# A change to a kernel

A Trainium2 kernel in Tile for eight cores. Each change is traced through the code before it is run; then its result is given, and at the end why.

## The inputs

From the reference program:

~~~python
D_MODEL = 2048
BATCH = 1
SEQ = 256
DEPTH = 2
PLE_DIM = 256
MIX_WIDTH = D_MODEL
DN_WIDTH = MIX_WIDTH // 2
HG_WIDTH = MIX_WIDTH - DN_WIDTH
DN_HEAD_DIM = 128
DN_HEADS = DN_WIDTH // DN_HEAD_DIM
HG_HEAD_DIM = 128
HG_HEADS = HG_WIDTH // HG_HEAD_DIM
CONV_WIDTH = 4
DN_CHUNK = 64
HG_CHUNK = 64
NORM_EPS = 1e-6
L2_EPS = 1e-6
SPLITS = (3 * DN_WIDTH, DN_WIDTH, DN_HEADS, DN_HEADS, HG_WIDTH, HG_WIDTH, HG_WIDTH, HG_WIDTH)
IN_WIDTH = sum(SPLITS)
kernel_name = "hybrid_gdn_hgrn2_parallel_heads"
_drawn_inputs = setup_float32
def setup_float32(seed: int = 0) -> dict:
    key = jax.random.key(0)
    ks = jax.random.split(key, 16)
    f32 = jnp.float32
    x = jax.random.normal(ks[0], (BATCH, SEQ, D_MODEL), f32)
    p = jax.random.normal(ks[1], (DEPTH, BATCH, SEQ, PLE_DIM), f32)
    norm_w = 1.0 + 0.02 * jax.random.normal(ks[2], (DEPTH, D_MODEL), f32)
    w_in = jax.random.normal(ks[3], (DEPTH, D_MODEL, IN_WIDTH), f32) * D_MODEL ** -0.5
    dn_conv_w = jax.random.normal(ks[4], (DEPTH, CONV_WIDTH, 3 * DN_WIDTH), f32) * CONV_WIDTH ** -0.5
    dn_A_log = jnp.log(jax.random.uniform(ks[5], (DEPTH, DN_HEADS), f32, 1.0, 16.0))
    dt = jnp.exp(jax.random.uniform(ks[6], (DEPTH, DN_HEADS), f32, np.log(1e-3), np.log(1e-1)))
    dn_dt_bias = dt + jnp.log(-jnp.expm1(-dt))
    dn_norm_w = 1.0 + 0.02 * jax.random.normal(ks[7], (DEPTH, DN_HEAD_DIM), f32)
    hg_lb_logits = 0.5 * jax.random.normal(ks[8], (DEPTH, HG_WIDTH), f32)
    hg_norm_w = 1.0 + 0.02 * jax.random.normal(ks[9], (DEPTH, HG_HEAD_DIM), f32)
    w_out = jax.random.normal(ks[10], (DEPTH, MIX_WIDTH, D_MODEL), f32) * MIX_WIDTH ** -0.5
    w_ple_up = jax.random.normal(ks[11], (DEPTH, PLE_DIM, D_MODEL), f32) * PLE_DIM ** -0.5
    w_ple_gate = jax.random.normal(ks[12], (DEPTH, D_MODEL, D_MODEL), f32) * D_MODEL ** -0.5
    final_norm_w = 1.0 + 0.02 * jax.random.normal(ks[13], (D_MODEL,), f32)
    return {"x": x, "p": p, "norm_w": norm_w, "w_in": w_in, "dn_conv_w": dn_conv_w,
            "dn_A_log": dn_A_log, "dn_dt_bias": dn_dt_bias, "dn_norm_w": dn_norm_w,
            "hg_lb_logits": hg_lb_logits, "hg_norm_w": hg_norm_w, "w_out": w_out,
            "w_ple_up": w_ple_up, "w_ple_gate": w_ple_gate, "final_norm_w": final_norm_w}
def setup_float32(seed=0):
    import zlib
    import numpy as np
    out = dict(_drawn_inputs(seed))
    spreads = {}
    factors = {'norm_w': 2.826,
     'dn_norm_w': 6.296,
     'hg_lb_logits': 3.452,
     'hg_norm_w': 6.043,
     'final_norm_w': 2.774}
    for name, (base, spread) in spreads.items():
        noise = np.random.default_rng([zlib.crc32(name.encode()), seed]).standard_normal(out[name].shape)
        drawn = base * np.exp(spread * noise) if base else spread * noise
        out[name] = __import__('jax').numpy.asarray(drawn.astype(out[name].dtype))
    for name, factor in factors.items():
        out[name] = (out[name] * factor).astype(out[name].dtype)
    return out
def setup_inputs():
    return {k: jnp.asarray(v).astype(jnp.bfloat16) for k, v in setup_float32(0).items()}
~~~

## The kernel

This version passes the check below. Parts that the changes do not touch are left out, as marked.

~~~python
from concourse import mybir
import concourse.bass as bass
import contextlib
F32 = mybir.dt.float32
BF = mybir.dt.bfloat16
I32 = mybir.dt.int32
ALU = mybir.AluOpType
ACT = mybir.ActivationFunctionType
ALL = ("core_a", "core_b", "hbm")
GROUPS = [list(range(8))]
EPS = 1e-6
SYNC = mybir.DependencyInfo(mybir.DependencyClass.Sync, mybir.DependencyReason.DATA)
# ... lines 13 to 22 left out
OFF = {"q": 0, "k": 1024, "v": 2048, "z": 3072, "hq": 4112, "hf": 5136, "hi": 6160, "hz": 7184}
LAT = 0.19
ET = mybir.EngineType
class Ev:
    def __init__(self, t=None):
        self.t = t
# ... lines 29 to 31 left out
class Sched:
# ... lines 33 to 36 left out
    def add(self, gen, prio=5, t=0.0):
# ... lines 38 to 59 left out
    def run(self):
        while self.threads:
            moved = True
            while moved:
                moved = False
                for th in list(self.threads):
# ... lines 66 to 86 left out
                    elif r[0] == "go":
# ... lines 88 to 92 left out
            cand = []
            for th in self.threads:
                if th.req[0] in self.clk:
                    s = self.start(th)
                    if s is not None:
                        cand.append((s, th.prio, th))
            assert cand, "schedule is stuck " + str([(t_.gen.__name__, t_.gen.gi_frame.f_lineno, t_.t, t_.req if t_.req[0] != "w" else "w") for t_ in self.threads])
            s0, _, first = min(cand, key=lambda c: (c[0], c[1]))
            e0 = first.req[0]
            s, _, th = min((c for c in cand if c[2].req[0] == e0 and c[0] <= s0 + (0.2 if e0 == "P" else 0.2)), key=lambda c: (c[1], c[0]))
            tok = None
            if len(th.req) > 2 and th.req[2] is not None:
                tok = Ev()
                self.rings[th.req[2]][1].append(tok)
            self.clk[e0] = s + th.req[1]
            th.t = s + th.req[1] + (th.req[3] if len(th.req) > 3 else LAT)
            self.step(th, tok)
def kernel(tc, ins, outs):
    nc = tc.nc
    ins = {k_: v_[tuple(slice(None) for _ in v_.shape)] for k_, v_ in ins.items()}
    with contextlib.ExitStack() as es:
        es.enter_context(
            tc.manual_schedule(
                engines={ET.PE, ET.Activation, ET.DVE, ET.Pool}
            )
        )
        build(tc, nc, ins, outs[0], es)
def build(tc, nc, ins, out, es):
    V, S, G, T = nc.vector, nc.scalar, nc.gpsimd, nc.tensor
    cst = es.enter_context(tc.sbuf_pool(name="cst", bufs=1))
    wp = es.enter_context(tc.sbuf_pool(name="wp", bufs=1))
    sb = es.enter_context(tc.sbuf_pool(name="sb", bufs=1))
    wk = es.enter_context(tc.sbuf_pool(name="wk", bufs=1))
    w2 = es.enter_context(tc.sbuf_pool(name="w2", bufs=2))
    pm = es.enter_context(tc.psum_pool(name="pm", bufs=1))
    pc = es.enter_context(tc.psum_pool(name="pc", bufs=2))
    pi = es.enter_context(tc.psum_pool(name="pi", bufs=2))
    pg = es.enter_context(tc.psum_pool(name="pg", bufs=2))
    sch = Sched({"mm": 4, "c": 2, "i": 2, "g": 2})
    acc = [pm.tile([128, 2, 256], F32, name=f"acc{b}") for b in range(2)]
    n_acc = [0]
    def mm_slot():
        i = n_acc[0]
        n_acc[0] += 1
        return acc[i % 2][:, (i // 2) % 2, :]
    S.preload_act_table_set("natural_log_exp_and_others")
    vec = sb.tile([48, 128], BF, name="vec")
    nc.sync.dma_start(out=vec[0:16, :], in_=ins["norm_w"][0].rearrange("(k p) -> k p", p=128))
    xs = sb.tile([128, 2, 2048], BF, name="xs", tag="b8a")
    x_ap = ins["x"][0].rearrange("(t p) d -> p t d", p=128)
    for t in range(2):
        nc.scalar.dma_start(out=xs[:, t, :], in_=x_ap[:, t, :])
    nc.sync.dma_start(out=vec[42:44, :], in_=ins["dn_norm_w"])
    nc.sync.dma_start(out=vec[44:46, :], in_=ins["hg_norm_w"])
    nc.sync.dma_start(out=vec[46:48, :], in_=ins["hg_lb_logits"])
    pid = nc.sync.partition_id()
# ... lines 149 to 155 stand in the diff
            W[l][nm] = wp.tile([128, 16, 144 if nm == "hf" else 128], BF, name=f"w{nm}{l}", tag=f"w{nm}")
        dst = W[l][nm][:, ks, 0:128]
        return nc.sync.dma_start(out=dst, in_=win[l][:, ks, bass.ds(pid * 128 + OFF[nm], 128)])
    def load_ba(l):
        return nc.sync.dma_start(out=W[l]["hf"][:, :, 128:144], in_=win[l][:, :, 4096:4112])
    def load_wide(which, l):
        src = ins["w_out" if which == "wo" else "w_ple_gate"]
        t_ = wp.tile([128, 16, 256], BF, name=f"{which}{l}", tag=which)
        (wo if which == "wo" else wg)[l] = t_
        return nc.sync.dma_start(out=t_[:], in_=src[l].rearrange("(k p) n -> p k n", p=128))
    pin = sb.tile([128, 2, 2, 256], BF, name="pin")
    def load_p(l):
        a = nc.sync.dma_start(out=pin[:, l, :, :], in_=ins["p"][l, 0].rearrange("(t p) d -> p t d", p=128))
        wu[l] = wp.tile([128, 2, 256], BF, name=f"wu{l}")
        b = nc.sync.dma_start(out=wu[l][:], in_=ins["w_ple_up"][l].rearrange("(k p) n -> p k n", p=128))
        return [a, b]
    def after(dmas, what):
        for d in dmas:
            tc.add_manual_dep(d.ins, what.ins.name, SYNC, reason="bulk load behind exchange")
    load_block(0, "k")
    nc.sync.dma_start(
        out=vec[16:40, :].unsqueeze(1),
        in_=ins["dn_conv_w"].rearrange("l t (c h d) -> (l t c) h d", c=3, d=128)[:, bass.ds(pid, 1), :],
    )
    nc.sync.dma_start(
        out=vec[40:42, :],
        in_=ins["norm_w"][1].rearrange("(k p) -> k p", p=128)[bass.ds(pid * 2, 2), :],
    )
    sc_in = sb.tile([128, 2, 2], BF, name="sc_in")
    nc.sync.dma_start(out=sc_in[:, 0, :], in_=ins["dn_A_log"].rearrange("l h -> h l").to_broadcast([128, 2]))
    nc.sync.dma_start(out=sc_in[:, 1, :], in_=ins["dn_dt_bias"].rearrange("l h -> h l").to_broadcast([128, 2]))
    xo = sb.tile([128, 2, 256], BF, name="xo")
    for nm in ("hf", "hq", "v", "q", "hi", "hz", "z"):
        load_block(0, nm)
        if nm == "hf":
            load_ba(0)
        if nm == "hq":
            nc.sync.dma_start(out=xo[:], in_=x_ap[:, :, bass.ds(pid * 256, 256)])
            load_p(0)
    load_wide("wo", 0)
    load_wide("wg", 0)
    load_block(1, "k")
    load_block(1, "hf")
    load_ba(1)
    fnw = sb.tile([128, 256], BF, name="fnw")
    ARR0 = {"k": 8.6, "hf": 12.5, "hq": 15.4, "v": 19.5, "q": 22.4, "hi": 25.3, "hz": 28.2, "z": 31.2}
    cc_ = cst.tile([128, 4], F32, name="cc_")
    V.memset(cc_[:, 0:1], 1.0)
    V.memset(cc_[:, 1:2], EPS)
    V.memset(cc_[:, 2:3], 128.0 * EPS * EPS)
    one_c, eps_c, epsq_c = cc_[:, 0:1], cc_[:, 1:2], cc_[:, 2:3]
    ones_bf = cst.tile([128, 128], BF, name="ones_bf")
    V.memset(ones_bf[:], 1.0)
    ones_f = cst.tile([128, 128], F32, name="ones_f")
    V.memset(ones_f[:], 1.0)
    o16_b = cst.tile([128, 128], BF, name="o16_b")
# ... lines 212 to 233 left out
    for nm in ("k", "q", "v"):
# ... lines 235 to 237 left out
    ss0 = sb.tile([128, 2], F32, name="ss0")
    sqj = sb.tile([128, 2048], BF, name="sqj", tag="Am")
    hT0 = sb.tile([128, 16, 256], BF, name="hT0", tag="b8b")
    nw0 = cst.tile([128, 16], F32, name="nw0")
    rcol0 = sb.tile([128, 2], F32, name="rcol0")
    ssh = sb.tile([128, 2, 2], F32, name="ssh")
    dgr = sb.tile([128, 2, 128], BF, name="dgr")
    ev_xn = [Ev(), Ev()]
    ge = sb.tile([128, 8, 128], BF, name="ge", tag="Qx")
# ... lines 247 to 254 left out
    h_in = sb.tile([128, 2, 256], F32, name="h_0")
    pT = sb.tile([128, 2, 2, 256], BF, name="pT")
    vpid = nc.vector.partition_id()
    ev_diag, ev_lm, ev_cm, ev_sc, ev_h0 = [Ev(), Ev()], Ev(), Ev(), Ev(), Ev()
    ev_hT = [Ev() for _ in range(4)]
# ... lines 260 to 266 left out
        tok = yield ("P", cost, tag)
# ... lines 268 to 277 left out
        tok = yield ("P", 0.1, "i")
# ... lines 279 to 283 left out
    def t_sq(t):
# ... lines 285 to 288 left out
        yield ("go", t_sqv(t, t0), 0)
        yield ("at", t0)
        yield ("A", 1.05)
        S.activation(sqj[:, 0:1024], xs[:, t, 0:1024], ACT.Square, accum_out=ssh[:, t, 0:1])
# ... lines 293 to 296 left out
        S.activation(rcol0[:, t : t + 1], ss0[:, t : t + 1], ACT.Ln, scale=1.0 / 2048, bias=eps_c)
        yield ("A", 0.1)
        S.activation(rcol0[:, t : t + 1], rcol0[:, t : t + 1], ACT.Exp, scale=-0.5)
# ... lines 300 to 304 left out
    ev_ss = [Ev(), Ev()]
    ev_rs0 = Ev()
    def t_sqv(t, t0):
# ... lines 308 to 311 left out
        V.scalar_tensor_tensor(
            sqj[:, 1024:2048], xs[:, t, 1024:2048], 1.0, xs[:, t, 1024:2048], op0=ALU.mult, op1=ALU.mult,
            accum_out=ssh[:, t, 1:2],
        )
        yield ("f", ev_ss[t])
    def t_xpose(t, q):
        yield ("w", ev_xn[t])
        pool, tag = ((pi, "i"), (pg, "g"))[q % 2]
        tok = yield ("P", 0.43, tag)
# ... lines 321 to 325 left out
        if q == 1 or (q == 3 and t == 0):
            for j in range(4):
                yield ("A", 0.25, None, 0.0)
                S.activation(
                    hT0[:, 4 * q + j, t * 128 : (t + 1) * 128], tp[:, j, :], ACT.Copy, scale=nw0[:, 4 * q + j : 4 * q + j + 1]
# ... lines 331 to 341 left out
    def t_vc():
        yield ("at", 8.8)
        tok = yield ("P", 0.1, "c")
# ... lines 345 to 355 left out
        yield ("go", t_diag3(), 12)
        yield ("go", t_diag2(), 4)
        yield ("go", t_lb(), 9)
    def t_diag2():
        for i in (0, 3, 6, 9, 2, 5, 8, 11):
            yield ("A", 0.29, None, 0.0)
            S.activation(diag[:, i, :], idb, ACT.Copy, scale=vc[:, 16 + i : 17 + i])
# ... lines 363 to 368 left out
    def t_lm():
# ... lines 370 to 374 left out
        V.tensor_tensor(lm[:, 0:7, :], ge[:, 0:7, :], ge[:, 1:8, :], op=ALU.subtract)
# ... lines 376 to 405 left out
    def t_lb():
# ... lines 407 to 410 left out
        V.tensor_scalar(lbt[:, 1:3], vc[:, 46:48], lbt[:, 0:1], None, op0=ALU.subtract)
# ... lines 412 to 422 left out
        tok = yield ("P", 0.3, "c")
# ... lines 424 to 428 left out
    def t_res():
        yield ("at", 21.0)
        for c in range(2):
# ... lines 432 to 436 left out
            S.activation(h_in[:, c, :], tp[:], ACT.Copy)
# ... lines 438 to 440 left out
    def layer(l):
        w = W[l]
        E = {}
        def ev(n):
            return E.setdefault(n, Ev())
        if l == 0:
# ... lines 447 to 449 left out
            E["rbc"] = E["rcol"] = Ev(0.0)
            h = h_in
            kgroups = [(list(range(4 * q, 4 * q + 4)), ev_hT[q]) for q in range(4)]
        else:
            evx = X["evx"]
            hk = [evx[:, :, k // 2, (k % 2) * 128 : (k % 2) * 128 + 128] for k in range(16)]
            hkt = [[hk[k][:, t, :] for t in range(2)] for k in range(16)]
            rbc = sb.tile([128, 256], F32, name="rbc1")
            rcol = sb.tile([128, 2], F32, name="rcol1")
            h = X["hn"]
        korder = list(range(16))
        evyb = sb.tile([128, 8, 256], BF, name=f"evyb{l}", tag="evyb")
        evya = sb.tile([128, 2, 8, 128], BF, name=f"evya{l}", tag="evya")
        evh = [sb.tile([128, 8, 256], BF, name=f"evh{l}{c}", tag=f"evh{c}") for c in range(2)]
# ... lines 464 to 471 left out
        else:
            X["open_a"] = open_a
        trig = {}
        def send(cc, slot, dst, src, key, delay=2.9, repeat="R p f -> S p R f"):
            inc = cc.remote_dma_broadcast_einops(dst, src, remote_sem=cc.sems[slot], repeat=repeat)
            trig[key] = cc.last_trigger
# ... lines 478 to 480 left out
        def part(nm, ps, ks, begin, end, skip=1, tt=None):
            n = 2 if tt is None else 3
            for i, k in enumerate(ks):
                if i % n == 0 and (i or skip):
                    last = i + n >= len(ks) and end
                    yield ("P", 0.225 if nm == "hf" else 0.2, None, LAT if last else 0.0)
# ... lines 487 to 491 left out
        def t_proj():
            blocks = ["k", "hf", "hq", "v", "q", "hi", "hz", "z"]
            for nm in blocks:
                if l == 0:
                    yield ("at", ARR0[nm])
                else:
                    yield ("w", X["arr"][nm])
                if l == 1 and nm in ("k", "hf"):
                    if nm == "k":
                        yield ("go", t_first("k"), 4)
                    else:
                        yield ("go", t_first("hf"), 5)
                        yield ("w", ev("first"))
                    continue
                if nm in ("hf", "hi"):
                    tok = yield ("P", 0.26, "c" if nm == "hf" else "mm", 0.0)
                    ps = hf_tile() if nm == "hf" else mm_slot().rearrange("p (a b) -> p a b", a=2)
                    yield from part(nm, ps, korder, True, True, 0, 0)
                    yield from part(nm, ps, korder, True, True, 1, 1)
                    yield ("go", (t_f if nm == "hf" else t_i)(ps, tok), PR[nm])
# ... lines 512 to 523 left out
                yield ("go", consume(nm, ps, tok), PR[nm])
            yield ("f", ev("proj"))
        def t_first(nm):
            yield ("w", X["x0"])
            if nm == "hf":
# ... lines 529 to 534 left out
            yield ("w", X["x1"])
            yield from part(nm, ps, korder, True, True, 1, 1)
            if nm == "k":
                yield ("go", consume("k", ps, tok), PR["k"])
            else:
                yield ("f", ev("first"))
                yield ("go", t_f(ps, tok), PR["hf"])
        PR = {"k": 1, "ba": 1, "q": 3, "hf": 2, "hi": 3, "hq": 2, "v": 3, "hz": 4, "z": 4}
        def consume(nm, ps, tok):
            if nm in ("k", "q", "v"):
                return t_conv(nm, ps, tok)
            if nm == "hq":
                return t_hq(ps, tok)
            return t_z(nm, ps, tok)
        def sigm(src, nm, tok=None, out=None):
            e = wk.tile([128, 256], F32, name=f"e_{nm}")
            yield ("A", 0.3)
            S.activation(e[:], src, ACT.Exp, scale=-1.0)
# ... lines 553 to 559 left out
            S.activation(out, e[:], ACT.Exp, scale=-1.0)
# ... lines 561 to 568 left out
        def t_conv(nm, ps, tok):
            xpad = xpads[nm]
            yield ("w", ev("rbc"))
            if l == 0:
                yield ("A", 0.3)
                S.activation(xpad[:, 3:259], ps[:], ACT.Copy)
# ... lines 575 to 591 left out
            if nm == "v":
# ... lines 593 to 597 left out
                for t in range(2):
                    yield ("A", 0.18, None, 0.0 if t == 0 else LAT)
                    S.activation(vt[:, t, :], vtp[:, t, :], ACT.Copy, scale=bcol[:, t : t + 1])
# ... lines 601 to 603 left out
            if nm == "q":
# ... lines 605 to 615 left out
                S.activation(sq[:], x_[:], ACT.Square, scale=0.128)
# ... lines 617 to 620 left out
            S.activation(sq[:], x_[:], ACT.Square)
# ... lines 622 to 626 left out
            S.activation(e[:], ssp[:], ACT.Ln, scale=1.0, bias=eps_c)
# ... lines 628 to 630 left out
            S.activation(r_[:], e[:], ACT.Exp, scale=-0.5)
# ... lines 632 to 637 left out
        def t_ba(ps, tok):
# ... lines 639 to 650 left out
            yield ("go", t_beta(), 1)
            yield from t_decay()
        def t_rms():
            yield ("w", X["b"])
            tok = yield ("P", 0.25, "g")
            rps = pg.tile([128, 258], F32, name="rps", tag="g")
            for t in range(2):
                T.matmul(
                    rps[:, 256 + t : 257 + t], X["evb"][:, t * 128 : (t + 1) * 128], o16_b[:, 0:1],
                    start=True, stop=True,
                )
            T.matmul(rps[:, 0:256], o16_b[:], X["evb"][:], start=True, stop=True)
            yield ("A", 0.1)
            S.activation(rcol[:], rps[:, 256:258], ACT.Ln, scale=1.0 / 2048, bias=eps_c)
            yield ("A", 0.36)
            S.activation(rbc[:], rps[:, 0:256], ACT.Ln, scale=1.0 / 2048, bias=eps_c)
            yield ("f", tok)
            yield ("A", 0.31, None, 0.0)
            S.activation(rbc[:], rbc[:], ACT.Exp, scale=-0.5)
            yield ("A", 0.1)
            S.activation(rcol[:], rcol[:], ACT.Exp, scale=-0.5)
            yield ("f", ev("rbc"), ev("rcol"))
        def t_beta():
            be = wk.tile([128, 2], F32, name="be")
            yield ("A", 0.1)
            S.activation(be[:], bac[:, :, 0], ACT.Exp, scale=-1.0)
# ... lines 677 to 681 left out
            S.activation(bcol[:], be[:], ACT.Exp, scale=-1.0)
# ... lines 683 to 697 left out
        def t_decay():
# ... lines 699 to 708 left out
            S.activation(ab[:], ab[:], ACT.Exp, scale=-1.0)
# ... lines 710 to 717 left out
            V.tensor_tensor(gh[:, 1, :], ab[:], gh[:, 0, :], op=ALU.subtract)
# ... lines 719 to 739 left out
            V.tensor_scalar(De[:, 0:256], sp[:, 0:256], scol[:, 0:1], 0.0, op0=ALU.subtract, op1=ALU.max)
            yield ("V", 0.2)
            V.tensor_scalar(De[:, 256:384], sp[:, 128:256], scol[:, 1:2], 0.0, op0=ALU.subtract, op1=ALU.max)
            yield ("f", tok)
            yield ("A", 0.5)
            S.activation(Dc[:], De[:], ACT.Exp, scale=nexpA[:, l : l + 1])
# ... lines 746 to 752 left out
        def t_at():
# ... lines 754 to 763 left out
            for t in range(2):
                yield ("go", t_inv(t), 0)
# ... lines 766 to 772 left out
        def t_inv(t):
            BT = wk.tile([128, 7, 128], BF, name=f"BT{t}")
            yield ("go", t_bt(t, BT), 0)
# ... lines 776 to 784 left out
            XY = w2.tile([128, 2, 128], BF, name=f"XY{t}")
            yield ("V", 0.14, None, 0.0)
            V.tensor_tensor(XY[:, 1, :], idb, BT[:, 0, :], op=ALU.add)
            yield ("A", 0.16)
            S.activation(XY[:, 0, :], tps[:], ACT.Copy)
            yield ("f", tok)
            for i in range(1, 7):
# ... lines 792 to 795 left out
                T.matmul(tps[:], BT[:, i, :], XY[:, 0, :], start=True, stop=True)
# ... lines 797 to 802 left out
                T.matmul(ups[:, 1, :], Tm[:], XY[:, 1, :], start=True, stop=True)
                if i < 6:
                    T.matmul(ups[:, 0, :], XY[:, 1, :], Tm[:], start=True, stop=True)
                nXY = w2.tile([128, 2, 128], BF, name=f"XY{t}")
                lo = 0 if i < 6 else 1
                yield ("A", 0.28 if i < 6 else 0.16)
                S.activation(nXY[:, lo:2, :], ups[:, lo:2, :], ACT.Copy)
                XY = nXY
                yield ("f", tok)
            Xf[t] = XY
            yield ("f", ev(f"X{t}"))
# ... lines 814 to 817 left out
        hq = wk.tile([128, 2, 128], BF, name="hq")
        EK = sb.tile([128, 2, 2, 8, 128], BF, name="EK", tag="b8a")
        EE, Kx = EK[:, 0], EK[:, 1]
        Qx = sb.tile([128, 2, 8, 128], BF, name="Qx", tag="Qx")
        Am = sb.tile([128, 2, 8, 128], BF, name="Am", tag="Am")
# ... lines 823 to 825 left out
        def t_f(ps, tok):
            yield ("go", t_ba(ps, tok2 := Ev()), 1)
            if l == 0:
                yield ("A", 0.3)
                S.activation(ef[:], ps[:, :, 0:128], ACT.Exp, scale=-1.0)
            else:
                yield ("w", ev("nrc"))
                for t in range(2):
                    yield ("A", 0.18, None, 0.0 if t == 0 else LAT)
                    S.activation(ef[:, t, :], ps[:, t, 0:128], ACT.Exp, scale=nrc[:, t : t + 1])
# ... lines 836 to 838 left out
        def t_i(ps, tok):
            if l == 0:
                yield ("A", 0.3)
                S.activation(hv[:], ps[:], ACT.Copy)
            else:
                yield ("w", ev("rcol"))
                for t in range(2):
                    yield ("A", 0.18, None, 0.0 if t == 0 else LAT)
                    S.activation(hv[:, t, :], ps[:, t, :], ACT.Copy, scale=rcol[:, t : t + 1])
# ... lines 848 to 856 left out
        def t_hf():
# ... lines 858 to 864 left out
            S.activation(sgf[:], l1[:], ACT.Exp, scale=-1.0)
# ... lines 866 to 868 left out
            if l == 1:
# ... lines 870 to 875 left out
                V.tensor_tensor(nh[:], l1[:], l2[:], op=ALU.subtract)
# ... lines 877 to 880 left out
            for t in range(2):
                for half in range(2):
                    yield ("go", t_ep(t, half), 2)
# ... lines 884 to 888 left out
            if l == 0:
                S.activation(hkk[:], ktp[:], ACT.Copy)
            else:
                S.activation(hkk[:], ktp[:], ACT.Copy, scale=lbp[:, 0:1])
            yield ("f", tok, ev("hkk"))
        def t_ep(t, half):
# ... lines 895 to 900 left out
            S.activation(EE[:, t, half * 4 : half * 4 + 4, :], ep[:], ACT.Exp, scale=-1.0)
            yield ("f", tok)
            left[f"E{t}"] -= 1
            if left[f"E{t}"] == 0:
                yield ("f", ev(f"E{t}"))
                yield ("go", t_qx(t), 2)
# ... lines 907 to 913 left out
        def t_hq(ps, tok):
# ... lines 915 to 922 left out
            yield from sigm(hqs[:], "hq", None, sg[:])
            yield ("V", 0.34)
            V.tensor_tensor(hq[:].rearrange("p t n -> p (t n)"), hqs[:], sg[:], op=ALU.mult)
            if l == 0:
                yield ("f", tok)
            yield ("f", ev("hq"))
        def t_qx(t):
            yield ("w", ev("hq"))
            yield ("V", 0.6)
            V.tensor_tensor(
                Qx[:, t], EE[:, t], hq[:, t, :].unsqueeze(1).to_broadcast([128, 8, 128]), op=ALU.mult
            )
            yield ("f", ev(f"Q{t}"))
        def t_am(t, half):
# ... lines 937 to 942 left out
            else:
# ... lines 944 to 946 left out
                T.matmul(ap_[:, 3, :], hkk[:, t, :], hq[:, t, :], start=True, stop=True)
# ... lines 948 to 952 left out
        def t_ax():
            yield ("w", ev("K0"), ev("Q1"))
            tok = yield ("P", 0.07, "g")
            xp_ = pg.tile([128, 128], F32, name="xp_", tag="g")
            T.matmul(xp_[:], Kx[:, 0, 4, :], Qx[:, 1, 7, :], start=True, stop=True)
            yield ("A", 0.16)
            S.activation(Ax[:], xp_[:], ACT.Copy)
            yield ("f", tok, ev("ax"))
        def t_oh():
            yield ("w", ev("am00"), ev("am01"), ev("am10"), ev("am11"), ev("ax"), ev("hv"))
            tok = yield ("P", 0.55, "g")
            oh = pg.tile([128, 256], F32, name="oh", tag="g")
            for i in range(8):
                T.matmul(oh[:, 0:128], hv[:, 0, :], Am[:, 0, i, :], start=i == 0, stop=i == 7)
            yield ("P", 0.6)
            for i in range(8):
                T.matmul(oh[:, 128:256], hv[:, 1, :], Am[:, 1, i, :], start=i == 0, stop=False)
            T.matmul(oh[:, 128:256], hv[:, 0, :], Ax[:], start=False, stop=True)
            yield from t_tail(oh, tok, "h", pg, "g")
        zg = {}
        def t_z(nm, ps, tok):
            which = "h" if nm == "hz" else "d"
            zi = ps
            if l == 1:
                zi = wk.tile([128, 256], F32, name=f"zs{nm}")
                yield ("w", ev("rbc"))
                yield ("V", 0.34)
                V.tensor_tensor(zi[:], ps[:], rbc[:], op=ALU.mult)
                yield ("f", tok)
            yield ("go", t_y(which, nm, zi, tok), 1 if nm == "z" else 0)
            yield ("w", ev("tab"))
            th = wk.tile([128, 256], F32, name=f"thz{nm}")
            yield ("A", 0.3)
            S.activation(th[:], zi[:], ACT.Tanh, scale=0.5)
            zg[nm] = th
            yield ("f", ev("t" + nm))
        def t_y(which, nm, zi, tok):
            wcol = (44 if nm == "hz" else 42) + l
            yield ("w", ev("on" + which))
            u = wk.tile([128, 256], F32, name=f"u{which}")
            yield ("V", 0.4)
            V.scalar_tensor_tensor(u[:], zi[:], vc[:, wcol : wcol + 1], on[which][:], op0=ALU.mult, op1=ALU.mult)
            yield ("w", ev("t" + nm))
            if l == 0:
                yield ("f", tok)
            if nm == "hz":
                y = wk.tile([128, 256], BF, name="yh")
                yield ("V", 0.34)
                V.scalar_tensor_tensor(y[:], zg[nm][:], 1.0, u[:], op0=ALU.add, op1=ALU.mult)
                send(AA["cc"], 0, evyb[:], y[:], "yb")
                yield ("fd", ev("yb"), 2.3)
                return
            y = wk.tile([128, 256], BF, name="yd")
            for t in range(2):
                ts = slice(t * 128, (t + 1) * 128)
                yield ("V", 0.2)
# ... lines 1009 to 1014 stand in the diff
            yield ("A", 0.31)
            S.activation(sq[:], o[:], ACT.Square)
            if which == "d":
                yield ("w", ev("sqq"))
            tk2 = yield ("P", 0.13 if which == "h" else 0.26, tag)
            ssq = pool.tile([128, 256], F32, name="ssq", tag=tag)
            if which == "d":
                T.matmul(ssq[:], ones_bf[:], sqq[0][:], start=True, stop=False)
            T.matmul(ssq[:], ones_bf[:], sq[:], start=which == "h", stop=True)
            ro = wk.tile([128, 256], F32, name=f"ro{which}")
            yield ("A", 0.36)
            S.activation(ro[:], ssq[:], ACT.Ln, scale=1.0 / 128, bias=eps_c if which == "h" else epsq_c)
            yield ("f", tk2)
            yield ("A", 0.31)
            S.activation(ro[:], ro[:], ACT.Exp, scale=-0.5)
            yield ("f", ev("ro" + which))
            on[which] = wk.tile([128, 256], F32, name=f"on{which}")
            yield ("V", 0.34)
            V.tensor_tensor(on[which][:], o[:], ro[:], op=ALU.mult)
            yield ("f", tok, ev("on" + which))
        def t_u():
            yield ("w", ev("X0"), ev("vt"))
            U = wk.tile([128, 2, 128], BF, name="U")
            tok = yield ("P", 0.07, "i")
            u0 = pi.tile([128, 128], F32, name="u0", tag="i")
            T.matmul(u0[:], Xf[0][:, 1, :], vt[:, 0, :], start=True, stop=True)
            yield ("V", 0.2)
            V.tensor_copy(U[:, 0, :], u0[:])
            yield ("f", tok)
            tok = yield ("P", 0.07, "i")
            u0 = pi.tile([128, 128], F32, name="u0", tag="i")
            T.matmul(u0[:], At[:, 128:256], U[:, 0, :], start=True, stop=True)
            r1 = wk.tile([128, 128], BF, name="r1")
            yield ("V", 0.2)
            V.tensor_tensor(r1[:], vt[:, 1, :], u0[:], op=ALU.add)
            yield ("f", tok)
            yield ("w", ev("X1"))
            tok = yield ("P", 0.07, "i")
            u0 = pi.tile([128, 128], F32, name="u0", tag="i")
            T.matmul(u0[:], Xf[1][:, 1, :], r1[:], start=True, stop=True)
            yield ("V", 0.2)
            V.tensor_copy(U[:, 1, :], u0[:])
            yield ("f", tok)
            yield ("w", ev("Pt"))
            tok = yield ("P", 0.26, "i")
            od = pi.tile([128, 256], F32, name="od", tag="i")
            T.matmul(od[:, 0:128], U[:, 0, :], Pt[:, 0:128], start=True, stop=True)
            T.matmul(od[:, 128:256], U[:, 0, :], Pt[:, 128:256], start=True, stop=False)
            T.matmul(od[:, 128:256], U[:, 1, :], Pt[:, 256:384], start=False, stop=True)
            yield from t_tail(od, tok, "d", pi, "i")
        uph = wk.tile([128, 2, 256], F32, name="uph")
        def t_up():
            yield ("at", 22.0 if l == 0 else 0.0)
            if l == 1:
                yield ("w", ev("X0"))
            for kk in range(2):
# ... lines 1071 to 1075 left out
                S.activation(pT[:, l, kk, :], tp[:], ACT.Copy)
                yield ("f", tok)
            for c in range(2):
                cs = slice(c * 128, (c + 1) * 128)
                tok = yield ("P", 0.26, "c")
                ups_ = pc.tile([128, 256], F32, name="upp", tag="c")
                for kk in range(2):
                    if l == 0:
                        T.matmul(ups_[:], wu[l][:, kk, cs], pT[:, l, kk, :], start=kk == 0, stop=kk == 1)
                    else:
                        T.matmul(ups_[:], pT[:, l, kk, cs], wu[l][:, kk, :], start=kk == 0, stop=kk == 1)
                yield ("A", 0.3)
                S.activation(uph[:, c, :], ups_[:], ACT.Copy, scale=0.5)
                yield ("f", tok)
            yield ("f", ev("up"))
        h1 = sb.tile([128, 2, 256], F32, name=f"h1_{l}", tag="h1")
        h2 = wk.tile([128, 2, 256], F32, name="h2")
        def t_out():
            yield ("w", ev("yb"), ev("proj"))
            for t in range(2):
                yield ("go", t_oy(t), 4 + 2 * t)
            for t in range(2):
                yield ("w", ev(f"ya{t}"), ev(f"oy{t}"))
                tok = yield ("P", 0.27, "mm", 0.0)
                ps = mm_slot().rearrange("p (c n) -> p c n", c=2)
                for c in range(2):
                    cs = slice(c * 128, (c + 1) * 128)
                    for R in range(8):
                        if R % 4 == 0 and (c or R):
                            yield ("P", 0.27, None, 0.0 if R < 4 else LAT)
                        T.matmul(ps[:, c, :], wo[l][:, R, cs], evya[:, t, R, :], start=R == 0, stop=R == 7)
                yield ("go", t_h(t, ps, tok), 0)
            yield ("f", ev("out"))
        def t_oy(t):
            ts = slice(t * 128, (t + 1) * 128)
            if t == 1:
                yield ("w", ev("oy0"))
            tok = yield ("P", 0.27, "mm", 0.0)
            ps = mm_slot().rearrange("p (c n) -> p c n", c=2)
            for c in range(2):
                cs = slice(c * 128, (c + 1) * 128)
                for R in range(8):
                    if R % 4 == 0 and (c or R):
                        yield ("P", 0.27, None, 0.0)
                    T.matmul(ps[:, c, :], wo[l][:, 8 + R, cs], evyb[:, R, ts], start=R == 0, stop=R == 7)
            yield ("f", ev(f"oy{t}"))
            yield ("go", t_hy(t, ps, tok), 1)
        def t_hy(t, ps, tok):
            ts = slice(t * 128, (t + 1) * 128)
            yield ("w", Ev(sch.clk["P"] + LAT))
            if l == 0:
                yield ("w", ev_h0)
            yield ("V", 0.34)
            V.tensor_tensor(h2[:, :, ts], ps, h[:, :, ts], op=ALU.add)
            yield ("f", ev(f"h2{t}"), tok)
        def t_h(t, ps, tok):
            ts = slice(t * 128, (t + 1) * 128)
            hb = wk.tile([128, 2, 128], BF, name=f"hb{t}")
            yield ("w", ev(f"h2{t}"))
            yield ("V", 0.34)
            V.tensor_tensor(hb[:], ps, h2[:, :, ts], op=ALU.add)
            send(AA["cc"], 3 + t, evh[t][:], hb[:].rearrange("p c n -> p (c n)"), f"h{t}")
            yield ("fd", ev(f"h{t}"), 2.4)
# ... lines 1139 to 1144 stand in the diff
            yield ("V", 0.34)
            V.tensor_tensor(h1[:, :, ts], ps, h2[:, :, ts], op=ALU.add)
            yield ("f", ev(f"hh{t}"), tok)
        B = {}
        def open_b():
            if l == 0:
                evx = sb.tile([128, 2, 8, 256], BF, name="evx", tag="b8b")
                evb = sb.tile([128, 256], BF, name="evb")
# ... lines 1153 to 1159 stand in the diff
        def t_tab():
            yield ("w", ev("roh"), ev("rod"))
            yield ("A", 1.3)
# ... lines 1163 to 1169 stand in the diff
            for t in range(2):
                yield ("w", ev(f"h{t}"))
                if l == 0:
                    tok = yield ("P", 0.0, "mm", 0.0)
                    ps = mm_slot().rearrange("p (c n) -> p c n", c=2)
                    for c in range(2):
                        cs = slice(c * 128, (c + 1) * 128)
                        for k in range(16):
                            if k % 4 == 0:
                                yield ("P", 0.27, None, 0.0 if k < 12 else LAT)
                            T.matmul(
                                ps[:, c, :], wg[l][:, k, cs],
                                evh[t][:, k // 2, (k % 2) * 128 : (k % 2) * 128 + 128], start=k == 0, stop=k == 15,
                            )
                    yield ("go", t_x(t, ps, tok), 0)
                else:
                    tok = yield ("P", 0.0, "mm", 0.0)
                    ps = mm_slot()
                    for k in range(16):
                        if k % 2 == 0:
                            yield ("P", 0.26, None, 0.0 if k < 14 else LAT)
                        T.matmul(
# ... lines 1192 to 1198 stand in the diff
            upw = wk.tile([128, 2, 256], F32, name="upw")
            hn = sb.tile([128, 2, 256], F32, name="h_1")
            sqn = wk.tile([128, 2, 256], BF, name="sqn")
            X["hn"] = hn
            hu = wk.tile([128, 2, 256], F32, name="hu")
            hws = [wk.tile([128, 2, 128], BF, name=f"hw{t}") for t in range(2)]
        def t_pre0():
            yield ("w", ev("up"))
            for c in range(2):
                yield ("A", 0.36)
                S.activation(upw[:, c, :], uph[:, c, :], ACT.Copy, scale=vc[:, 40 + c : 41 + c])
            for t in range(2):
                ts = slice(t * 128, (t + 1) * 128)
                yield ("w", ev(f"h2{t}"))
                yield ("V", 0.34)
                V.tensor_tensor(hu[:, :, ts], h2[:, :, ts], uph[:, :, ts], op=ALU.add)
                yield ("f", ev(f"hu{t}"))
        def t_pre(t, ps, tok):
            ts = slice(t * 128, (t + 1) * 128)
            yield ("w", ev(f"hu{t}"))
            yield ("V", 0.34)
            V.tensor_tensor(h1[:, :, ts], ps, hu[:, :, ts], op=ALU.add)
            yield ("f", tok)
            for c in range(2):
                yield ("A", 0.2)
                S.activation(huw[:, c, ts], h1[:, c, ts], ACT.Copy, scale=vc[:, 40 + c : 41 + c])
            yield ("f", ev(f"pre{t}"))
        def t_x(t, ps, tok):
            ts = slice(t * 128, (t + 1) * 128)
            th = wk.tile([128, 2, 128], F32, name=f"th{t}")
            yield ("A", 0.3)
            S.activation(th[:], ps, ACT.Tanh, scale=0.5)
            yield ("f", ev(f"th{t}"), tok)
            yield ("w", ev(f"pre{t}"))
            m_ = wk.tile([128, 2, 128], F32, name=f"m{t}")
            yield ("V", 0.34)
            V.tensor_tensor(m_[:], th[:], upw[:, :, ts], op=ALU.mult)
            yield ("V", 0.34)
            V.tensor_tensor(hws[t][:], m_[:], huw[:, :, ts], op=ALU.add)
            send(B["cc"], t, X["evx"][:, t], hws[t][:].rearrange("p c n -> p (c n)"), f"x{t}")
            yield ("fd", X[f"x{t}"], 2.35)
            yield ("go", t_hn(t, th), 3)
        def t_hn(t, th):
            ts = slice(t * 128, (t + 1) * 128)
            yield ("V", 0.34)
            V.tensor_tensor(hn[:, :, ts], th[:], uph[:, :, ts], op=ALU.mult)
            yield ("V", 0.34)
            V.tensor_tensor(hn[:, :, ts], hn[:, :, ts], h1[:, :, ts], op=ALU.add)
            yield ("A", 0.36)
            S.activation(sqn[:, :, ts], hn[:, :, ts], ACT.Square)
            yield ("f", ev(f"sq{t}"))
        def t_b():
            yield ("w", ev("sq0"), ev("sq1"))
            tok = yield ("P", 0.26, "g")
            bss = pg.tile([16, 256], F32, name="bss", tag="g")
            for c in range(2):
                T.matmul(bss[:], ones_bf[:, 0:16], sqn[:, c, :], start=c == 0, stop=c == 1)
            bsl = sb.tile([16, 256], BF, name="bsl")
            yield ("A", 0.3)
            S.activation(bsl[:], bss[:], ACT.Copy)
            yield ("f", tok, ev("bsl"))
            send(B["cc"], 2, X["evb"][:], bsl[:], "b", repeat="R p f -> S (R p) f")
# ... lines 1261 to 1273 stand in the diff
            of = sb.tile([128, 2, 8, 256], BF, name="of", tag="b8b")
        def t_hu():
            for t in range(2):
                yield ("w", ev(f"hh{t}"))
                tok = yield ("P", 0.3, "c")
                tp = pc.tile([128, 256], F32, name="tpf", tag="c")
                for c in range(2):
                    T.transpose(tp[:, c * 128 : (c + 1) * 128], h1[:, c, t * 128 : (t + 1) * 128], idf[:])
                yield ("w", ev("up"))
                yield ("V", 0.34)
                V.tensor_tensor(hu[:, t, :], tp[:], uph[:, t, :], op=ALU.add)
                yield ("f", tok, ev(f"hu{t}"))
        def t_fin(t, ps, tok):
            th = wk.tile([128, 256], F32, name=f"th{t}")
            yield ("A", 0.3)
            S.activation(th[:], ps[:], ACT.Tanh, scale=0.5)
            yield ("f", tok, ev(f"th{t}"))
            yield ("w", ev(f"hu{t}"), ev("up"))
            m_ = wk.tile([128, 256], F32, name=f"m{t}")
            yield ("V", 0.34)
# ... lines 1294 to 1328 stand in the diff
            )
        if l == 0:
            sch.add(t_nw(), 0)
            sch.add(t_fill(pc, "c", [], [], 6.5), 20)
            for t in range(2):
                sch.add(t_sq(t), 0)
            for t in range(2):
                for q in range(4):
                    sch.add(t_xpose(t, q), 1)
            sch.add(t_vc(), 1)
            sch.add(t_sc(), 4)
            sch.add(t_lm(), 4)
            sch.add(t_cm(), 8)
            sch.add(t_res(), 3)
        t0 = 0.0
        sch.add(t_proj(), 5, t0)
        sch.add(t_nrc(), 1, t0)
        if l == 1:
            sch.add(t_rms(), 0, t0)
        sch.add(t_at(), 0, t0)
        sch.add(t_u(), 0, t0)
        for t in range(2):
            for half in range(2):
                sch.add(t_am(t, half), 2, t0)
        sch.add(t_ax(), 2, t0)
        sch.add(t_oh(), 1, t0)
        sch.add(t_up(), 3 if l == 0 else 7, t0)
        sch.add(t_out(), 4, t0)
        sch.add(t_tab(), 0, t0)
        if l == 1:
            sch.add(t_tab2(), 0, t0)
            for g in X["late"]:
                sch.add(g(), 0, t0)
        sch.add(t_gate(), 4, t0)
        sch.add(t_fill(pg, "g", [ev("proj"), ev("onh"), ev("ond")], [ev("ya0")]), 20, t0)
        sch.add(t_fill(pg, "g", [ev("out")], [ev("h0")]), 20, t0)
        if l == 0:
            sch.add(t_pre0(), 3, t0)
            X["late"] = [t_b, t_tab2]
            sch.add(t_fill(pg, "g", [ev("gate")], [X["x0"]]), 20, t0)
        else:
            sch.add(t_hu(), 3, t0)
# ... lines 1371 to 1376 stand in the diff
~~~

## The check

Each version is built for the chip and then run in the instruction-level simulator with its race detector on. The run must end, and the outputs must be finite and agree with the reference within bounds. A version can fail by a data race, a semaphore race, a deadlock, NaN or inf, wrong values, a read of memory that it has not written, or a refusal by the build. The simulator fills memory that was never written with NaN and refuses most reads of bytes that still belong to an earlier tile. Tile gives a tile its slot at its first write; tiles of one tag take their slots in the order in which the code first writes them, while other ready work may be reordered; a deadlock over slots is found when the kernel is built.

## Change 1, to the kernel above

~~~diff
--- before.py
+++ after.py
@@ -149,7 +149,7 @@
     W = [dict() for _ in range(2)]
     wo, wg, wu = [None] * 2, [None] * 2, [None] * 2
     win = [ins["w_in"][l].rearrange("(k p) n -> p k n", p=128) for l in range(2)]
-    HALF = {0: slice(0, 16, 2), 1: slice(1, 16, 2), None: slice(0, 16)}
+    HALF = {0: slice(0, 8), 1: slice(8, 16), None: slice(0, 16)}
     def load_block(l, nm, half=None):
         ks = HALF[half]
         if nm not in W[l]:
@@ -1009,6 +1009,8 @@
                 V.scalar_tensor_tensor(y[:, ts], zg["z"][:, ts], 1.0, u[:, ts], op0=ALU.add, op1=ALU.mult)
                 send(AA["cc"], 1 + t, evya[:, t], y[:, ts], f"ya{t}")
                 yield ("fd", ev(f"ya{t}"), 2.0 if t == 0 else 2.5)
+                if l == 0 and t == 1:
+                    after([load_block(1, "hq", 0)], trig["ya1"])
         on = {}
         def t_tail(o, tok, which, pool, tag):
             sq = wk.tile([128, 256], BF, name=f"osq{which}")
@@ -1139,6 +1141,8 @@
             if t == 1:
                 AA["ctx"].__exit__(None, None, None)
                 open_b()
+                if l == 0:
+                    after([load_block(1, "hq", 1)], trig["h1"])
             yield ("go", (t_pre if l == 0 else t_h1)(t, ps, tok), 0)
         def t_h1(t, ps, tok):
             ts = slice(t * 128, (t + 1) * 128)
@@ -1153,7 +1157,7 @@
                 X["evx"], X["evb"] = evx, evb
                 shared = [evx[:], evb[:]]
             else:
-                B["z"] = [sb.tile([128, 8, 258], BF, name=f"evz{t}") for t in range(2)]
+                B["z"] = [sb.tile([128, 8, 129], F32, name=f"evz{t}") for t in range(2)]
                 shared = [B["z"][0][:], B["z"][1][:]]
             B["ctx"] = tc.collective(replica_groups=GROUPS, shared_outs=shared, sems=3 if l == 0 else 2)
             B["cc"] = B["ctx"].__enter__()
@@ -1163,7 +1167,7 @@
             S.preload_act_table_set("exp_and_others")
             yield ("f", ev("tab"))
         def t_tab2():
-            yield ("w", *([ev("bsl")] if l == 0 else [ev("th0"), ev("th1")]))
+            yield ("w", *([ev("bsl")] if l == 0 else [ev("sqf0"), ev("sqf1")]))
             yield ("A", 1.3)
             S.preload_act_table_set("natural_log_exp_and_others")
         def t_gate():
@@ -1192,7 +1196,7 @@
                             ps[:], evh[t][:, k // 2, (k % 2) * 128 : (k % 2) * 128 + 128], wg[l][:, k, :],
                             start=k == 0, stop=k == 15,
                         )
-                    yield ("go", t_fin(t, ps, tok), 0)
+                    yield ("go", t_fin(t, ps, tok), t)
             yield ("f", ev("gate"))
         if l == 0:
             huw = wk.tile([128, 2, 256], F32, name="huw")
@@ -1261,13 +1265,13 @@
             yield ("fd", X["b"], 2.4)
             B["ctx"].__exit__(None, None, None)
             X["open_a"]()
-            d = [load_block(1, nm) for nm in ("hq", "v", "q", "hi", "hz", "z")]
+            d = [load_block(1, nm) for nm in ("v", "q", "hi", "hz", "z")]
             d += [load_wide("wo", 1)] + load_p(1) + [load_wide("wg", 1)]
             d.append(
                 nc.sync.dma_start(out=fnw[:], in_=ins["final_norm_w"].unsqueeze(0).to_broadcast([128, 256]))
             )
             after(d, trig["b"])
-            for nm, off in (("hq", 4.0), ("v", 6.9), ("q", 9.8), ("hi", 12.7), ("hz", 15.6), ("z", 18.5)):
+            for nm, off in (("v", 5.7), ("q", 8.6), ("hi", 11.5), ("hz", 14.4), ("z", 17.3)):
                 X["arr"][nm].t = X["b"].t - 2.4 + off
         if l == 1:
             hu = sb.tile([128, 2, 256], F32, name="hut")
@@ -1294,35 +1298,32 @@
             V.tensor_tensor(m_[:], th[:], uph[:, t, :], op=ALU.mult)
             yield ("V", 0.34)
             V.tensor_tensor(m_[:], m_[:], hu[:, t, :], op=ALU.add)
-            zo = wk.tile([128, 258], BF, name=f"zo{t}")
-            ssf = wk.tile([128, 1], F32, name=f"ssf{t}")
+            zo = wk.tile([128, 129], F32, name=f"zo{t}")
+            zb = zo[:, 0:128].bitcast(BF)
             jq = wk.tile([128, 256], F32, name=f"jq{t}", tag=f"th{t}")
             yield ("A", 0.4)
-            S.activation(jq[:], m_[:], ACT.Square, accum_out=ssf[:])
-            yield ("V", 0.34)
-            V.tensor_tensor(zo[:, 0:256], m_[:], fnw[:], op=ALU.mult)
-            yield ("V", 0.07)
-            V.tensor_copy(zo[:, 256:257], ssf[:])
-            yield ("V", 0.07)
-            V.tensor_tensor(zo[:, 257:258], ssf[:], zo[:, 256:257], op=ALU.subtract)
+            S.activation(jq[:], m_[:], ACT.Square, accum_out=zo[:, 128:129])
+            yield ("f", ev(f"sqf{t}"))
+            yield ("V", 0.34)
+            V.tensor_tensor(zb, m_[:], fnw[:], op=ALU.mult)
             evz = B["z"][t]
             send(B["cc"], t, evz[:], zo[:], f"z{t}")
             yield ("fd", ev(f"zz{t}"), 2.6)
             yield ("w", ev(f"zz{t}"))
             sst = wk.tile([128, 1], F32, name=f"sst{t}")
             yield ("V", 0.1)
-            V.tensor_reduce(sst[:], evz[:, :, 256:258], op=ALU.add, axis=mybir.AxisListType.XY)
+            V.tensor_reduce(sst[:], evz[:, :, 128:129], op=ALU.add, axis=mybir.AxisListType.XY)
             yield ("A", 0.1)
             S.activation(sst[:], sst[:], ACT.Ln, scale=1.0 / 2048, bias=eps_c)
             yield ("A", 0.1)
             S.activation(sst[:], sst[:], ACT.Exp, scale=-0.5)
             yield ("go", t_fin_a(t, evz, sst), 0)
             yield ("V", 0.8)
-            V.tensor_scalar(of[:, t, 0:5, :], evz[:, 0:5, 0:256], sst[:], None, op0=ALU.mult)
+            V.tensor_scalar(of[:, t, 0:5, :], evz[:, 0:5, 0:128].bitcast(BF), sst[:], None, op0=ALU.mult)
             yield ("f", ev(f"ov{t}"))
         def t_fin_a(t, evz, sst):
             yield ("A", 0.8)
-            S.activation(of[:, t, 5:8, :], evz[:, 5:8, 0:256], ACT.Copy, scale=sst[:])
+            S.activation(of[:, t, 5:8, :], evz[:, 5:8, 0:128].bitcast(BF), ACT.Copy, scale=sst[:])
             yield ("w", ev(f"ov{t}"))
             (nc.sync if t == 0 else nc.scalar).dma_start(
                 out=out[0, t * 128 : (t + 1) * 128, :], in_=of[:, t].rearrange("p r n -> p (r n)")
@@ -1371,6 +1372,6 @@
         sch.run()
         if l == 1:
             B["ctx"].__exit__(None, None, None)
-    X = {"x0": Ev(), "x1": Ev(), "b": Ev(), "arr": {n: Ev(0.0 if n in ("k", "hf") else None) for n in ("k", "q", "hf", "hi", "hq", "v", "hz", "z")}}
+    X = {"x0": Ev(), "x1": Ev(), "b": Ev(), "arr": {n: Ev(0.0 if n in ("k", "hf", "hq") else None) for n in ("k", "q", "hf", "hi", "hq", "v", "hz", "z")}}
     layer(0)
     layer(1)
~~~

### Trace

**Step 1. Inventory.**
- `HALF` changes from interleaved even/odd slices to contiguous halves, which touches only `load_block`.
- `t_y` issues `load_block(1, "hq", 0)` behind `trig["ya1"]` in layer 0, into tag `whq` of `wp` (bufs 1).
- `t_h` issues `load_block(1, "hq", 1)` behind `trig["h1"]` in layer 0.
- `evz{t}` goes from `[128, 8, 258]` bf16 to `[128, 8, 129]` fp32.
- Layer 1's `t_tab2` waits on `sqf0/sqf1` instead of `th0/th1`.
- `t_fin` gets priority `t`.
- `t_b` drops `hq` from its loads and its arrival list.
- `t_fin` packs 256 bf16 and one fp32 sum into `zo`, and the receivers read through `bitcast`.
- `X["arr"]["hq"]` starts at 0.0.

**Step 2. Do the two halves fill the tile?** The `whq` tile is `[128, 16, 128]`. Half 0 gives `ks = slice(0, 8)`, so the destination is `[:, 0:8, 0:128]` and the source `win[1][:, 0:8, pid*128+4112 ...]`. Half 1 covers k = 8..15. The first call creates `W[1]["hq"]`; the second finds it through `if nm not in W[l]`. Matmuls k = 0, 7, 8 and 15 all read loaded rows, and no row is loaded twice. Other callers pass `half=None` and get `slice(0, 16)`.

**Step 3. Is the old `hq` weight still being read when half 0 arrives?** The tag has one slot. Layer 0's readers of `whq` are emitted by `t_proj` in block order k, hf, hq, v, q, hi, hz, z. The new call sits in `t_y` for `z`, started from `consume("z")` after the z block, so every layer-0 `hq` matmul is already in the code. First writes therefore run `hq0`, then `hq1`. Tile holds the new DMA for the release of the old tile.

**Step 4. Do the trigger names exist?** `send(AA["cc"], 1 + t, evya[:, t], y[:, ts], f"ya{t}")` with t = 1 sets `trig["ya1"]` through `trig[key] = cc.last_trigger`, before the new line. `t_h` with t = 1 sends under `f"h{t}"`, so `trig["h1"]` exists too. The `AA` context has exited by then, but `trig` holds the instruction itself; `trig["b"]` is likewise stored by `send` in a layer-local dict. `after` accepts a list whose elements have `.ins`, and `load_block` returns the `dma_start` result.

**Step 5. Can the waiting DMAs close a cycle on the sync queue?** Half 0 waits for `ya1`, whose data needs z, `on["d"]` and the layer-0 loads; all those loads come earlier in the code and do not depend on half 0. Half 1 waits for `h1`, which needs `wo0`, both exchanges and `h2`, again earlier work. Later sync loads in `t_b` wait on `b`, later still. Layer-1 `hq` matmuls wait on half 1, but nothing leading to `h1` sits behind those matmuls, since layer 1 is emitted after layer 0's `sch.run()`. Every edge points backwards.

**Step 6. Does the earlier `hq` projection upset layer 1?** In `t_proj`, `k` and `hf` are sent to `t_first`, and the loop waits `ev("first")`, fired after `yield ("w", X["x1"])` and the second `hf` part. So `hq` follows arrival of both `evx` halves. It now passes `X["arr"]["hq"]` without waiting for `b`. The next block, `v`, waits on an Ev whose `.t` is set in `t_b`.
`t_b` needs `sq0`, `sq1` and a `g` slot; `t_rms` needs `X["b"]` and a `g` slot. Neither needs an `mm` slot held by `hq`. PE's `bss` matmul may queue behind `hq` matmuls, which wait for both halves and `evx` and not for `b`, so it gets its turn. The lines that pick the slot for `hq` and the head of `t_hq` are left out; they are unchanged.

**Step 7. Can an accumulation group in one bank be broken?** `acc[i % 2][:, (i // 2) % 2, :]` puts slots i and i+2 in one bank. The skill's PSUM page warns that a second `first_mm` clears the other group's bits. If `k` takes slot i, `hq` takes i+1, in the other bank. The next taker of `k`'s bank is `v`, which follows `b`'s arrival and the whole `hq` part. The `k` part needs only `x1` and has PE priority 4 against 5, so it is finished by then. Layer 0's gate groups are complete before `x0/x1`.

**Step 8. Is the packed layout consistent?** One row of `zo` is 129 × 4 = 516 bytes, equal to the former 258 × 2. `zb` covers words 0..127, that is 256 bf16, matching `m_` and `fnw`. The square sum goes to word 128, bytes 512..515. Together they write all 129 words before `send` reads `zo[:]`, and ScalarE and VectorE write disjoint bytes. The destination per rank is 129 words, the same count as the source.
A bf16 pair viewed as fp32 takes its exponent from the upper bf16, so finite values stay finite words; the send moves them without a cast, both sides being fp32.

**Step 9. Are receiver reads right?** `evz[:, :, 128:129]` is `[128, 8, 1]`; the XY sum gives `[128, 1]` fp32. That is the eight partial sums, formerly hi + lo bf16 pairs. `evz[:, 0:5, 0:128].bitcast(BF)` is `[128, 5, 256]` with middle step 258, against `of[:, t, 0:5, :]` of the same shape; 5:8 gives three rows. Starts fall at multiples of 516 bytes, aligned for both dtypes. `ssf` has no remaining reader, and `zo[:, 256:...]` no longer occurs.

**Step 10. Does the table preload order hurt?** `sqf{t}` is fired once per `t_fin`, in layer 1's own `E`, so `t_tab2` ends. Both Squares now precede the preload, under `exp_and_others`. The set's membership for Square is not listed, but layer 0's `t_hn` runs Square before `bsl`, hence before its own `t_tab2`, under that same set. Should `Ln` for t = 0 be emitted before the preload, the skill's ScalarE page says a load is normally placed before every activation that needs one, so this is cost only.

**Step 11. Priority and space.** `t_fin` at priority 1 for t = 1 alters only emission order; the two write separate tiles, or separate slices `t` of `of`, and use slots `t` of `B["cc"]`. `evz` and `zo` keep their bytes, and the `ssf` tiles disappear.

**Step 12. Forecast.** No fault was found. The riskiest access is the early overwrite of `whq`, closed by the z block following `hq` in `blocks` and Tile's slot release; next is the packed `zo`, whose 129 words are all written before the send. What remains is how `bitcast` treats a sliced tile, which the printed lines use plainly with fitting shapes. The version is expected to pass.

Verdict before the run: it passes the check (chance of passing: 87 in 100).

### Result

The version passed the check.

## Why change 1 passed

A near version produced NaN or inf:

~~~text
concourse.bass_interp.WorkerFailure: Worker process crashed during simulation: 3 (exit code 1), 4 (exit code 1)
Worker 3 raised bass_rust.NonfiniteError: zo0_1963 has 1 nan elements, 0.0030281007751937986%
(The other workers' errors are in this exception's `raised`, and on stderr.)
~~~

From that version to this one:

~~~diff
--- before.py
+++ after.py
@@ -1158,5 +1158,5 @@
                 shared = [evx[:], evb[:]]
             else:
-                B["z"] = [sb.tile([128, 8, 258], BF, name=f"evz{t}") for t in range(2)]
+                B["z"] = [sb.tile([128, 8, 129], F32, name=f"evz{t}") for t in range(2)]
                 shared = [B["z"][0][:], B["z"][1][:]]
             B["ctx"] = tc.collective(replica_groups=GROUPS, shared_outs=shared, sems=3 if l == 0 else 2)
@@ -1299,11 +1299,12 @@
             yield ("V", 0.34)
             V.tensor_tensor(m_[:], m_[:], hu[:, t, :], op=ALU.add)
-            zo = wk.tile([128, 258], BF, name=f"zo{t}")
+            zo = wk.tile([128, 129], F32, name=f"zo{t}")
+            zb = zo[:, 0:128].bitcast(BF)
             jq = wk.tile([128, 256], F32, name=f"jq{t}", tag=f"th{t}")
             yield ("A", 0.4)
-            S.activation(jq[:], m_[:], ACT.Square, accum_out=zo[:, 256:258].bitcast(F32))
+            S.activation(jq[:], m_[:], ACT.Square, accum_out=zo[:, 128:129])
             yield ("f", ev(f"sqf{t}"))
             yield ("V", 0.34)
-            V.tensor_tensor(zo[:, 0:256], m_[:], fnw[:], op=ALU.mult)
+            V.tensor_tensor(zb, m_[:], fnw[:], op=ALU.mult)
             evz = B["z"][t]
             send(B["cc"], t, evz[:], zo[:], f"z{t}")
@@ -1312,5 +1313,5 @@
             sst = wk.tile([128, 1], F32, name=f"sst{t}")
             yield ("V", 0.1)
-            V.tensor_reduce(sst[:], evz[:, :, 256:258].bitcast(F32), op=ALU.add, axis=mybir.AxisListType.XY)
+            V.tensor_reduce(sst[:], evz[:, :, 128:129], op=ALU.add, axis=mybir.AxisListType.XY)
             yield ("A", 0.1)
             S.activation(sst[:], sst[:], ACT.Ln, scale=1.0 / 2048, bias=eps_c)
@@ -1319,9 +1320,9 @@
             yield ("go", t_fin_a(t, evz, sst), 0)
             yield ("V", 0.8)
-            V.tensor_scalar(of[:, t, 0:5, :], evz[:, 0:5, 0:256], sst[:], None, op0=ALU.mult)
+            V.tensor_scalar(of[:, t, 0:5, :], evz[:, 0:5, 0:128].bitcast(BF), sst[:], None, op0=ALU.mult)
             yield ("f", ev(f"ov{t}"))
         def t_fin_a(t, evz, sst):
             yield ("A", 0.8)
-            S.activation(of[:, t, 5:8, :], evz[:, 5:8, 0:256], ACT.Copy, scale=sst[:])
+            S.activation(of[:, t, 5:8, :], evz[:, 5:8, 0:128].bitcast(BF), ACT.Copy, scale=sst[:])
             yield ("w", ev(f"ov{t}"))
             (nc.sync if t == 0 else nc.scalar).dma_start(
~~~

The place that could most easily have broken is the packed row `zo`, where 256 bf16 outputs and one fp32 sum of squares share 516 bytes. The near version declared it `[128, 258]` BF and wrote the sum through `accum_out=zo[:, 256:258].bitcast(F32)`. Its low 16 bits then stood as a bf16 element. When those bits carry an all-ones exponent and a nonzero mantissa, that element reads as NaN, although the sum is finite.

The message fits: 128 × 258 = 33024 elements, and one of them is 0.0030281 %, the figure printed for `zo0_1963`. So the check counted bf16 elements. The message names no column, but the diff leaves one place: both versions compute the same bf16 outputs and the same sum, the passing run's outputs are finite and agree with the reference, and the upper half of a finite sum is a finite bf16, so only a sum's low half can be the NaN.

`zo = wk.tile([128, 129], F32, ...)` prevents this. The sum fills word 128 whole, `accum_out=zo[:, 128:129]`. In the other 128 words, `zb` puts two bf16 values, and the upper one supplies the word's whole exponent, so finite outputs give finite words. `evz`, now `[128, 8, 129]` F32, receives the same words under the same dtype.

The deciding rule is that each operand is judged in the dtype of the view through which it is read; the send reads `zo[:]` with no bitcast, so in the tile's declared dtype, and the message's count fits that. The kernel before the change kept bf16 but stored the sum as two rounded bf16 values, each finite.

On a chip. No chip run of this version is shown, and a pass in the simulator leaves that open.

The trace in hindsight. The forecast was right, and step 8 decided it: the exponent comes "from the upper bf16, so finite values stay finite words". Step 12 ranked the early `whq` overwrite above the packed `zo`; the near version's run shows that `zo` is where a small difference fails. The pass settles, for the simulator, the `bitcast` of a sliced tile left open there. Steps 6 and 7 rested partly on left-out lines that pick the slots in `t_first` and for `hq`; step 10 inferred that Square belongs to `exp_and_others` from layer 0's order.

To carry over. When values of two dtypes are packed into one tile, check what each element reads as in the dtype of every view through which it is read, which is the tile's declared dtype where the read takes no bitcast: the low half of an fp32 value seen as bf16 can be NaN, while two finite bf16 values seen as one fp32 word stay finite.
